# A change to a kernel

A Trainium2 kernel in raw Bass. Each change is traced through the code before it is run; then its result is given, and at the end why.

## The inputs

From the reference program:

~~~python
D_MODEL = 1024
BATCH = 1
SEQ = 512
DEPTH = 1
ATTN_WIDTH = D_MODEL // 2
ATTN_HEAD_DIM = 64
ATTN_QK_DIM = ATTN_HEAD_DIM // 2
ATTN_HEADS = ATTN_WIDTH // ATTN_HEAD_DIM
POOL_WIDTH = D_MODEL // 4
POOL_WINDOWS = (2, 4, 8, 16)
POOL_GROUPS = len(POOL_WINDOWS)
POOL_GROUP_DIM = POOL_WIDTH // POOL_GROUPS
CONV_WIDTH = D_MODEL // 4
CONV_GROUPS = 4
CONV_K = 3
MIX_WIDTH = ATTN_WIDTH + POOL_WIDTH + CONV_WIDTH
IN_WIDTH = 3 * ATTN_WIDTH + POOL_WIDTH + 3 * CONV_WIDTH
D_FF = ((8 * D_MODEL // 3 + 255) // 256) * 256
Q_BLOCK = 128
EPS = 1e-6
HEAD_DIM = 64
NA_HEADS = 8
NB_HEADS = 8
NB_KV_HEADS = 2
GRID_W = 64
NA_KH_MAX = 8
NA_KW = 16
WIN = 128
BLOCK = 128
ROPE_THETA = 10000.0
D_FF_2 = 2816
WIDTH_A = NA_HEADS * HEAD_DIM
WIDTH_BQ = NB_HEADS * HEAD_DIM
WIDTH_BKV = NB_KV_HEADS * HEAD_DIM
D_IN = 3 * WIDTH_A + WIDTH_BQ + 2 * WIDTH_BKV + 2 * D_MODEL
_drawn_inputs = setup_inputs
def setup_inputs(seed=0):
    out = dict(first_inputs(seed))
    for name, value in second_inputs(seed + 1).items():
        if name != "x":
            out[name + "_2"] = value
    return out
def setup_inputs(seed=0):
    import zlib
    import numpy as np
    out = dict(_drawn_inputs(seed))
    spreads = {}
    factors = {'lambda_q1': 8.0,
     'lambda_k1': 8.0,
     'lambda_q2': 5.505,
     'lambda_k2': 8.0,
     'ffn1_norm_2': 6.576,
     'mix_norm_2': 8.0,
     'na_rpb_2': 8.0,
     'sink_logit_2': 8.0,
     'ffn2_norm_2': 19.583,
     'final_norm_2': 7.539}
    for name, (base, spread) in spreads.items():
        noise = np.random.default_rng([zlib.crc32(name.encode()), seed]).standard_normal(out[name].shape)
        drawn = base * np.exp(spread * noise) if base else spread * noise
        out[name] = __import__('jax').numpy.asarray(drawn.astype(out[name].dtype))
    for name, factor in factors.items():
        out[name] = (out[name] * factor).astype(out[name].dtype)
    return out
~~~

## The kernel

This version passes the check below. Parts that the changes do not touch are left out, as marked.

~~~python
from contextlib import ExitStack, contextmanager
import concourse.bass as bass
import numpy as np
from concourse import mybir
P = 128
T = 512
D = 1024
KD = D // P
TT = T // P
FF = 2816
KF = FF // P
HALF = KF // 2
H = 8
DQ1 = 32
DH = 64
# ... lines 16 to 23 left out
KIND = [0, 1, 1, 2]
# ... lines 25 to 37 left out
ROW_OF, _at = {}, 0
for _name, _rows in VECTORS:
    ROW_OF[_name] = _at
# ... lines 41 to 44 left out
def constants():
# ... lines 46 to 60 left out
    half = DH // 2
# ... lines 62 to 79 left out
def repeat(eng, times, slopes):
    before = [(c, c.n, s) for c, s in slopes]
    with eng.Fori(0, times) as i:
        for c, _, s in before:
            c.i, c.slope = i, s
        yield i
    for c, n, s in before:
        assert c.n - n == s, (c.n - n, s)
        c.n, c.i = n + s * times, None
def program(nc, ins, out):
    ctx = ExitStack()
    with ctx:
        def sem(name):
            return ctx.enter_context(nc.semaphore(name))
        BASE = 16512
        LINE, PAGE = 64, 2048
        END = nc.sbuf_usable_end
        area = {"at": BASE}
        def place(name, shape, dt=F32, at=None):
            size = int(np.prod(shape[1:])) * BYTES
            size += -size % LINE
            where = area["at"] if at is None else at
            if at is None:
                area["at"] += size
                assert area["at"] <= END, (name, area["at"], END)
            return nc.alloc_sbuf_tensor_at(name, list(shape), dt, offset=where)
# ... lines 106 to 113 left out
        ident = place("ident", [P, P])
        turn_m = place("turn_m", [P, P])
        rows = place("rows", [P, P])
        vcol = place("vcol", [P, P])
# ... lines 118 to 123 left out
        rcol = place("rcol", [P, 16])
# ... lines 125 to 129 left out
        rsub = place("rsub", [P, 32])
        ms2 = place("ms2", [P, 4])
        area["at"] += -area["at"] % PAGE
        x = place("x_res", [P, KD, T])
# ... lines 134 to 139 stand in the diff
        w_lo = place("w_lo", [P, 2, HALF * P], F32R)
        sub8 = place("sub8", [P, 4])
        lamrow = place("lamrow", [P, 200])
        area["at"] += -area["at"] % PAGE
        acc = place("acc", [P, 2, T])
        sq = place("sq", [P, 2, 2, T])
        rs = place("rs", [P, T])
        rs_half = place("rs_half", [P, T])
        rs_fin = place("rs_fin", [P, T])
        OVER = area["at"]
        BIG_SIZE = 2 * KF * T * BYTES
        BIG = END - BIG_SIZE
        BIG -= BIG % PAGE
        BIG_END = BIG + BIG_SIZE
        eps = small[:, 0:1]
        mean_d = small[:, 1:2]
# ... lines 156 to 160 left out
        (hid_hi, hid_lo), _ = region(BIG, BIG_END, [("hid_hi", [P, KF, T], F32R), ("hid_lo", [P, KF, T], F32R)])
        (t_gate, t_silu, t_hid), _ = region(OVER, BIG, [(n, [P, T], F32) for n in ("t_gate", "t_silu", "t_hid")])
# ... lines 163 to 193 left out
        ya_lo = place("ya_lo", [P, 4, T], F32R, BIG2 + size4)
        m_hi = place("m_hi", [P, KD, T], F32R, BIG2 + 2 * size4)
        yb_hi = place("yb_hi", [P, 4, T], F32R, BIG2 + 4 * size4)
# ... lines 197 to 203 stand in the diff
        near_rows = nc.dram_tensor("near_rows", (P, H * DR * SPAN), F32, kind="Internal").ap()
        v_rows = nc.dram_tensor("v_rows", (T, T), F32, kind="Internal").ap()
        S_V, S_Q0, S_MIX1 = 0, 4, 6
        S_SIDE, S_OUT1 = 20, 28
        S_GU = [36, 96, 206]
        S_DN = [80, 140, 250]
# ... lines 210 to 237 left out
        filled = [sem(f"bank_filled{b}") for b in range(8)]
        emptied = [sem(f"bank_emptied{b}") for b in range(8)]
# ... lines 240 to 248 left out
        squared, summed = sem("squared"), sem("summed")
        cols_set, scale_set, root2 = sem("cols_set"), sem("scale_set"), sem("root2")
# ... lines 251 to 253 left out
        x_new = sem("x_new")
# ... lines 255 to 258 left out
        o_final, tok_set = sem("o_final"), [sem("tok_set0"), sem("tok_set1")]
        scored2, summed2, branch_set, t_set = sem("scored2"), sem("summed2"), sem("branch_set"), sem("t_set")
        dve_step, pool_step = sem("dve_step"), sem("pool_step")
        SQUARES = {"out1": 0, "down0": 8, "down1": 24, "out2": 32, "down2": 40}
        NEW_X = {"out1": 0, "down0": 8, "down1": 16, "out2": 24, "down2": 32}
        SUM0 = 2
        GEN = {"proj1": 0, "y": 1, "ffn0": 2, "ffn1": 3, "mix2": 4, "ffn2": 5}
        bank, before, full, free_at = {}, {}, {}, {}
        last_turn, n_full, n_free = {}, [0] * 8, [0] * 8
        def plan(name, b, complete=None, read=None):
            if complete is None:
                n_full[b] += 1
                complete = (filled[b], n_full[b])
            if read is None:
                n_free[b] += 1
                read = (emptied[b], n_free[b])
            bank[name], before[name], full[name], free_at[name] = b, last_turn.get(b), complete, read
            last_turn[b] = name
        def plan_slab(name, b, s, read=None):
# ... lines 278 to 309 left out
        def plan_scale(name, nth, two=False):
            plan(("sum", name), 6)
            if name == "ffn0":
                plan(("scale", name), 7, read=(scaled_x, KD))
            elif two:
                plan(("scale", name), 7)
                plan(("scale2", name), 6, read=(scale_set, nth))
            else:
                plan(("scale", name), 7, read=(scale_set, nth))
        def plan_ffn(f):
            for n in range(KF):
                m, s = KF * f + n + 1, S_GU[f] + 2 * n
                plan_slab(("gate", f, n), 4 if n == 0 else 0, s, (gate_scaled, m - KF) if f else (gate_act, m))
# ... lines 323 to 329 stand in the diff
            plan_slab(("out1", n), 4 + n % 2, S_OUT1 + n, (x_new, NEW_X["out1"] + n + 1))
        plan_scale("ffn0", 0)
        plan_ffn(0)
        plan_scale("ffn1", 1, two=True)
# ... lines 334 to 339 left out
        plan("kb_turn", 6)
# ... lines 341 to 346 left out
        for u in range(UN2):
            for j in range(2):
                plan(("s2", u, j), 2 * (u % 2) + j)
                plan(("t2", u, j), 4 + j)
        for g in range(UN2 // 4):
            plan(("o2", g), 6)
        for s_ in range(S_MIX2 + 1, S_MERGE):
            plan_slab(("slab", s_), 7, s_)
        for n in range(KD):
            plan_slab(("gb", n), 0, S_MERGE + 2 * n, (sb_set, n + 1))
            plan(("a", n), 1, read=(branch_set, 2 * n + 1))
            plan_slab(("b", n), 2, S_MERGE + 2 * n + 1, (branch_set, 2 * n + 2))
        for n in range(KD):
# ... lines 360 to 370 stand in the diff
        def slot_of(n, i=None, step=1):
            return bass.ds(n if i is None else i * step + n, 1)
        N_CONSTS = 16
# ... lines 374 to 394 left out
        def wait_filled(eng, name, n=None, i=None, step=1):
            key = name if n is None else (*name, n)
            s_, v = full[key]
            if i is not None:
                v = along(lambda m: full[(*name, m)][1], n, i, step)
            eng.wait_ge(s_, v)
            return bank[key]
        def wait_emptied(eng, name):
            eng.wait_ge(*free_at[name])
# ... lines 404 to 415 left out
        def _(pe):
            def bank_of(name):
                return bank[name]
            def take(name, n=None, i=None, step=1):
                key = name if n is None else (*name, n)
                if i is not None:
                    key = (*name, n)
                    assert before[key] == (*name, n - step)
                    pe.wait_ge(free_at[key][0], along(lambda m: free_at[(*name, m)][1], n - step, i, step))
                elif before[key] is not None:
                    pe.wait_ge(*free_at[before[key]])
                return bank[key]
# ... lines 428 to 433 left out
            def await_slab(s, i=None, step=1):
                pe.wait_ge(w_ready, s + 1 if i is None else i * step + s + 1)
            def chunk(o, s, js, xs, ready=None, start=True, stop=True):
                last = None
                for n, (j, (b_hi, b_lo)) in enumerate(zip(js, xs)):
                    if ready is not None:
                        pe.wait_ge(ready[0], ready[1] + n + 1)
                    w = tile(s, j)
                    last = three(o, *w, b_hi, b_lo, start and n == 0, stop and n == len(js) - 1)
                return last
# ... lines 444 to 542 left out
            for t in range(UN1 + 1):
# ... lines 544 to 581 left out
                if u >= 0 and u % 2:
# ... lines 583 to 597 left out
                    last.then_inc(filled[b], 1)
# ... lines 599 to 604 left out
            sub_sums(3).then_inc(filled[b], 1)
            side_chunk(5)
            pe.wait_ge(sub_scaled, 1)
            for c in range(4):
# ... lines 609 to 614 left out
                last.then_inc(filled[b], 1)
                if c < 2:
                    side_chunk(6 + c)
            for n in range(KD):
                await_slab(S_OUT1 + n)
                b = take(("out1", n))
                chunk(psum[:, b, :], S_OUT1 + n, range(4), hs[0:4], (h_ready, 8 * GEN["y"] + 4)).then_inc(w_used, 1)
            def out_proj(key, s0, xs, js, ready):
                def two(n0, i=None):
                    for n in (n0, n0 + 1):
                        await_slab(s0 + n, i, 2)
                        b = take((key,), n, i, 2)
                        chunk(psum[:, b, :], s0 + n, js, xs, ready).then_inc(w_used, 1)
# ... lines 628 to 633 left out
            def token_sums(name, phase, kinds=1):
                pe.wait_ge(summed, SUM0 + SQUARES[phase] + KD * kinds)
                b = take(("sum", name))
                for m in range(kinds):
                    for i in range(TT):
                        last = pe.matmul(psum[:, b, 4 * m + i:4 * m + i + 1], acc[:, m, P * i:P * i + P], mean_d,
                                         start=True, stop=True)
                last.then_inc(filled[b], 1)
            def spread(key, col, ready):
                pe.wait_ge(cols_set, ready)
# ... lines 644 to 647 left out
                last.then_inc(filled[b], 1)
            pe.wait_ge(*free_at[("sub", 3)])
            b = take(("sum", "ffn0"))
            for part_, ready in ((acc[:, 0, :], (summed, SUM0 + KD - 1)), (sq[:, 1, 0, :], (squared, KD))):
# ... lines 652 to 654 left out
                for i in range(TT):
                    last = pe.matmul(psum[:, b, i:i + 1], part_[:, P * i:P * i + P], mean_d,
                                     start=ready[0] is summed and i == 0, stop=ready[0] is squared, skip_group_check=True)
            last.then_inc(filled[b], 1)
            warm(6)
            spread(("scale", "ffn0"), 4, 1)
            warm(20)
            def ffn(f, sums, spreads):
                s0 = S_GU[f]
                h0 = 8 * GEN[f"ffn{f}"]
                def pair(n, i=None):
                    for key, sl in (("gate", 0), ("up", 1)):
                        await_slab(s0 + 2 * n + sl, i, 2)
                        b = take((key, f), n, i)
# ... lines 669 to 676 stand in the diff
                            b = take(("down", f), n, i, 2) if half == 0 else bank_of(("down", f, n))
                            ks = range(HALF * half, HALF * half + HALF)
                            chunk(psum[:, b, :], s, range(HALF), [(hid_hi[:, k, :], hid_lo[:, k, :]) for k in ks],
                                  (hid_ready, KF * f + HALF * half), half == 0, half == 1).then_inc(w_used, 1)
                def first_pair():
                    for n, key in enumerate(("gate", "up")):
                        await_slab(s0 + n)
                        take((key, 0, 0))
                    for k, n in sorted(((k, n) for k in range(KD) for n in range(2)), key=lambda p: p[0] + 2.5 * p[1]):
                        key = ("gate", "up")[n]
                        pe.wait_ge(h_ready, h0 + k + 1)
                        last = three(psum[:, bank_of((key, 0, 0)), :], *tile(s0 + n, k), *hs[k], k == 0, k == KD - 1)
# ... lines 689 to 694 left out
                pair(1)
                with repeat(pe, KF - 2, []) as i:
                    pair(2, i)
# ... lines 698 to 705 stand in the diff
                spread(("scale2", "ffn1"), 4, 3)
            ffn(1, lambda: token_sums("ffn1", "down0", 2), spreads_ffn1)
            for s in range(S_PROJ2, S_PROJ2 + 4):
                await_slab(s)
                for i in range(TT):
                    b = take(("va", i)) if s == S_PROJ2 else i
                    for j in range(2):
                        k = 2 * (s - S_PROJ2) + j
                        pe.wait_ge(h_ready, 8 * GEN["mix2"] + k + 1)
                        ts = slice(P * i, P * i + P)
                        ws = slice(T * j, T * j + T)
# ... lines 717 to 724 left out
            await_slab(s)
# ... lines 726 to 732 left out
            def rope_turn(name, src, n):
# ... lines 734 to 736 left out
                pe.matmul(psum[:, b, :], turn_m[:, :], src, start=True, stop=True).then_inc(filled[b], 1)
# ... lines 738 to 744 left out
            def weigh_values(g):
# ... lines 746 to 762 left out
                last.then_inc(filled[b], 1)
            for t in range(UN2 + 2):
                if t < UN2:
# ... lines 766 to 774 left out
                    for j in range(2):
# ... lines 776 to 783 left out
                        pe.matmul(psum[:, b, 0:width2(t)], q_, k_, start=True, stop=True).then_inc(filled[b], 1)
# ... lines 785 to 795 left out
                if 0 <= u < UN2:
                    for j in range(2):
# ... lines 798 to 802 left out
                        last.then_inc(filled[b], 1)
            wait_emptied(pe, ("o2", UN2 // 4 - 1))
            ab = [(ya_hi[:, k, :], ya_lo[:, k, :]) for k in range(4)], [(yb_hi[:, k, :], yb_lo[:, k, :]) for k in range(4)]
            def gates(n, i=None):
                await_slab(S_MERGE + 2 * n, i, 2)
                b = take(("gb",), n, i)
                chunk(psum[:, b, :], S_MERGE, range(KD), hs).then_inc(w_used, 1)
                await_slab(S_MERGE + 2 * n + 1, i, 2)
                b = take(("a",), n, i)
                chunk(psum[:, b, :], S_MERGE + 1, range(0, 4), ab[0]).then_inc(filled[b], 1)
                b = take(("b",), n, i)
                chunk(psum[:, b, :], S_MERGE + 1, range(4, 8), ab[1]).then_inc(w_used, 1)
            gates(0)
            with repeat(pe, KD - 1, []) as i:
# ... lines 817 to 832 stand in the diff
                sp.dma_start(x_tok[:, i, :], ins["x"][0, P * i:P * i + P, :]).then_inc(x_landed, 16)
            def ada_half(h):
                for k in range(KD):
                    dst, src = (v.rearrange("p (m d) -> p m d", m=2)[:, :, T * h:T * h + T]
                                for v in (ada_w[:, k, :], ins["w_ada"][0, P * k:P * k + P, 0:2 * D]))
# ... lines 838 to 872 left out
            def ffn(f, w_gate, w_up, w_down):
# ... lines 874 to 878 left out
                down = w_down.rearrange("(k p) n -> p k n", p=P)
# ... lines 880 to 928 left out
        def _(act):
# ... lines 930 to 991 left out
            def exps(t, j):
# ... lines 993 to 995 left out
                for m in range(2):
                    at = 2 * j + m
                    act.activation(p1[:, t % 2, j, m, :], p1[:, t % 2, j, m, :], ACT.Exp,
                                   bias=quad[:, t % 2, 4 + at:5 + at], scale=-(2.0 ** -(2 * c + j + 1)),
# ... lines 1000 to 1070 left out
            for c in range(4):
                split_high(S_SIDE + 6 + c)
                act.wait_ge(y_set, c + 1)
                act.activation(h_hi[:, c, :], k1[:, c, :], ACT.Identity).then_inc(h_high, 1)
            def wait_summed(phase, n, i, kinds=1):
                v = SUM0 + SQUARES[phase] + kinds * (n - 1)
                act.wait_ge(summed, v if i is None else i * 2 * kinds + v)
            def square(n, i, m=0, scale=1.0):
                act.activation(sq[:, n % 2, m, :], x[:, slot_of(n, i, 2), :], ACT.Square, scale=scale).then_inc(squared, 1)
            def col_of(name, n, i, step):
                return vcol[:, slot_of(ROW_OF[name] + n, i, step)]
            def wait_new(phase, n, i, step):
                v = NEW_X[phase] + n + 1
                act.wait_ge(x_new, v if i is None else i * step + v)
# ... lines 1085 to 1093 left out
            def out_chunks(phase, s0, col):
                def pair(n0, i=None):
                    for n in (n0, n0 + 1):
                        wait_summed(phase, n, i)
                        split_high(s0 + n + 1, i, 2)
                        wait_new(phase, n, i, 2)
# ... lines 1100 to 1104 left out
            def root(name):
                b = wait_filled(act, ("sum", name))
                act.activation(rcol[:, 0:4], psum[:, b, 0:4], ACT.Sqrt, bias=eps).then_inc(emptied[b], 1)
# ... lines 1108 to 1114 left out
            def ffn(f, between, down, last=False):
                s0 = S_GU[f]
                def pair(n, i=None):
# ... lines 1118 to 1125 left out
                    else:
                        v = KF * (f - 1) + n + 1
                        act.wait_ge(gate_scaled, v if i is None else i + v)
                        act.activation(t_silu[:, :], t_gate[:, :], ACT.Silu).then_inc(gate_act, 1)
# ... lines 1130 to 1133 left out
                    act.activation(hid_hi[:, slot_of(n, i), :], t_hid[:, :], ACT.Identity).then_inc(hid_high, 1)
                pair(0)
                with repeat(act, KF - 2, []) as i:
                    pair(1, i)
                pair(KF - 1)
                def down_pair(n0, i=None):
                    for n in (n0, n0 + 1):
                        s = S_DN[f] + 2 * n
                        wait_summed(f"down{f}", n, i, 2 if f == 0 else 1)
# ... lines 1143 to 1152 stand in the diff
                square(n, i)
                square(n, i, 1, col_of("g_final", n, i, 2))
            ffn(0, lambda: None, down0)
            def scale_ffn1():
                b = wait_filled(act, ("sum", "ffn1"))
                act.activation(ms2[:, :], psum[:, b, 4:8], ACT.Identity)
                root("ffn1")
                act.wait_ge(root2, 1)
                act.activation(rcol[:, 0:4], rcol[:, 12:16], ACT.Sqrt, bias=eps).then_inc(root2, 1)
# ... lines 1162 to 1170 left out
            act.wait_ge(cols_set, 4)
            for i in range(TT):
                b = wait_filled(act, ("va", i))
                act.activation(va[:, i, :], psum[:, b, :], ACT.Identity, scale=rcol[:, 4 + i:5 + i]).then_inc(emptied[b], 1)
# ... lines 1175 to 1178 left out
            last.then_inc(emptied[b], 1)
            for s in range(S_QB, S_QB + 5):
                split_high(s)
            for t in range(UN2 + 3):
                if t < UN2:
# ... lines 1184 to 1187 left out
                    for j in range(2):
                        if not windowed:
                            wait_emptied(act, ("s2", t, j))
                        act.activation(p2[:, t % 2, j, 0:w], p2[:, t % 2, j, 0:w], ACT.Exp, bias=st[:, j:j + 1],
                                       scale=-1.0, accum_out=st[:, 2 + j:3 + j]).then_inc(expd2, 1)
# ... lines 1193 to 1195 left out
                if 0 <= u < UN2:
                    for j in range(2):
# ... lines 1198 to 1202 left out
                        last.then_inc(emptied[b], 1)
# ... lines 1204 to 1212 left out
            def gates(n, i=None):
# ... lines 1214 to 1220 left out
                act.activation(m_hi[:, slot_of(n, i), :], t_m[:, :], ACT.Identity).then_inc(m_high, 1)
            split_high(S_MERGE + 1)
            with repeat(act, KD - 1, []) as i:
# ... lines 1224 to 1226 left out
            def down2(n, i):
                wait_new("down2", n, i, 2)
                square(n, i)
# ... lines 1230 to 1241 stand in the diff
            def done(ins_):
                ins_.then_inc(dve_step, 1)
                steps.n += 1
                dve.wait_ge(dve_step, steps.now())
            for at, value in ((cact_wide[:, :, :], 0.0), (eps, EPS), (mean_d, 1.0 / D), (one_col, 1.0), (small[0:DH, 12:13], 1.0 / DH),
# ... lines 1247 to 1250 left out
            for k in range(KD):
                if k == 4:
                    b = wait_filled(dve, "vectors")
                    dve.tensor_copy(vcol[:, 0:N_ROWS], psum[:, b, 0:N_ROWS]).then_inc(emptied[b], 1)
                b = wait_filled(dve, ("x", k))
                dve.tensor_copy(x[:, k, :], psum[:, b, :]).then_inc(emptied[b], 1)
            wait_emptied(dve, "vectors")
            dve.wait_ge(x_root, 1)
            dve.reciprocal(rcol[:, 8:12], rcol[:, 4:8]).then_inc(x_normed, 1)
            def mod_group(j, n):
                b = wait_filled(dve, ("mod", j))
                dve.tensor_tensor(modc[:, KD * j:KD * j + n], psum[:, b, 0:n], vcol[:, KD * j:KD * j + n], ALU.add)\
                   .then_inc(emptied[b], 1)
                wait_emptied(dve, ("mod", j))
            def mod_scale(dst, at, g):
                dve.scalar_tensor_tensor(out=dst[:, :], in0=modc[:, at:at + KD], scalar=1.0,
                                         in1=vcol[:, ROW_OF[g]:ROW_OF[g] + KD], op0=ALU.add, op1=ALU.mult).then_inc(mod_set, 1)
            def mod_step(r):
# ... lines 1269 to 1275 left out
                else:
                    dve.wait_ge(mod_added, r)
                    dve.scalar_tensor_tensor(out=mod_acc, in0=row, scalar=cact[:, k:k + 1], in1=mod_acc, op0=ALU.mult,
                                             op1=ALU.add).then_inc(mod_added, 1)
# ... lines 1280 to 1284 left out
            def first_half(h):
                b = wait_filled(dve, ("rows", h))
                dve.tensor_copy(mod_rows[:, 2 * P * h:2 * P * h + 2 * P], psum[:, b, 0:2 * P]).then_inc(emptied[b], 1)
# ... lines 1288 to 1290 left out
                dve.tensor_tensor(modc[:, SC1 + 4 * h:SC1 + 4 * h + 4], psum[:, b, 4:8],
                                  vcol[:, SC1 + 4 * h:SC1 + 4 * h + 4], ALU.add).then_inc(emptied[b], 1)
                wait_emptied(dve, ("mod0", h))
                g = ROW_OF["g_mix"] + 4 * h
                dve.scalar_tensor_tensor(out=scale1[:, 4 * h:4 * h + 4], in0=modc[:, SC1 + 4 * h:SC1 + 4 * h + 4],
                                         scalar=1.0, in1=vcol[:, g:g + 4], op0=ALU.add, op1=ALU.mult).then_inc(mod_set, 1)
# ... lines 1297 to 1470 left out
            def token_scale(name):
                wait_emptied(dve, ("sum", name))
                dve.reciprocal(rcol[:, 4:8], rcol[:, 0:4]).then_inc(cols_set, 1)
            def take_scale(name, s):
                split_low(s)
                b = wait_filled(dve, ("scale", name))
                dve.tensor_copy(rs[:, :], psum[:, b, :]).then_inc(scale_set, 1)
                dve.wait_ge(*free_at[("scale", name)])
# ... lines 1479 to 1482 left out
            b = wait_filled(dve, ("scale", "ffn0"))
            for k in range(KD + 1):
# ... lines 1485 to 1489 left out
                if k:
# ... lines 1491 to 1493 left out
                    dve.scalar_tensor_tensor(out=h_lo[:, j, :], in0=x_scaled[:, j % 4, :],
                                             scalar=modc[:, SH2 + j:SH2 + j + 1], in1=h_hi[:, j, :].bitcast(F32),
                                             op0=ALU.add, op1=ALU.subtract).then_inc(h_ready, 1)
            def ffn(f, between, before_down, down, last=False):
                s0 = S_GU[f]
                def pair(n, i=None):
# ... lines 1500 to 1503 left out
                    if f:
                        b = wait_filled(dve, ("gate", f), n, i)
                        dve.tensor_tensor(t_gate[:, :], psum[:, b, :], rs[:, :], ALU.mult).then_inc(gate_scaled, 1)
# ... lines 1507 to 1518 left out
                if f == 0:
# ... lines 1520 to 1522 left out
                    with repeat(dve, KF - 2 - KD, []) as i:
                        pair(1 + KD, i)
                else:
                    with repeat(dve, KF - 2, []) as i:
# ... lines 1527 to 1529 left out
                def down_pair(n0, i=None):
                    for n in (n0, n0 + 1):
                        s = S_DN[f] + 2 * n
# ... lines 1533 to 1539 stand in the diff
            def down0(n, i):
                add_gated(("down", 0), "down0", n, i, GT2)
                next_low("down0", GEN["ffn1"], n, i, gff[:, slot_of(n, i, 2)])
            ffn(0, lambda: None, lambda: mod_group(GT2 // KD, KD), down0)
            def scale_ffn1():
                wait_emptied(dve, ("sum", "ffn1"))
                dve.reciprocal(rcol[:, 8:12], rcol[:, 0:4]).then_inc(cols_set, 1)
                dve.wait_ge(cols_set, 2)
                done(dve.tensor_tensor(rcol[:, 12:16], ms2[:, :], rcol[:, 8:12], ALU.mult))
                dve.tensor_tensor(rcol[:, 12:16], rcol[:, 12:16], rcol[:, 8:12], ALU.mult).then_inc(root2, 1)
                dve.wait_ge(root2, 2)
                done(dve.reciprocal(rcol[:, 4:8], rcol[:, 0:4]))
                dve.tensor_tensor(rcol[:, 4:8], rcol[:, 4:8], rcol[:, 8:12], ALU.mult).then_inc(cols_set, 1)
                split_low(S_GU[1] + 2)
                b = wait_filled(dve, ("scale", "ffn1"))
                dve.tensor_copy(rs_fin[:, :], psum[:, b, :]).then_inc(emptied[b], 1)
# ... lines 1556 to 1559 left out
            def add_scaled(name, phase, n, i):
                b = wait_filled(dve, name, n, i, 2)
                at = slot_of(n, i, 2)
                dve.tensor_tensor(t_gate[:, :], psum[:, b, :], rs_half[:, :], ALU.mult).then_inc(t_set, 1)
                v = {"down1": 0, "down2": KD}[phase] + n + 1
                dve.wait_ge(t_set, v if i is None else i * 2 + v)
                dve.tensor_tensor(x[:, at, :], t_gate[:, :], x[:, at, :], ALU.add).then_inc(x_new, 1)
                wait_new(phase, n, i, 2)
# ... lines 1568 to 1580 left out
            def embed(name, dst):
                b = wait_filled(dve, name)
                dve.tensor_tensor(z_t, psum[:, b, :], sin_sb[:, :], ALU.mult).then_inc(emptied[b], 1)
                done(dve.tensor_tensor(z_c, dst, cos_sb[:, :], ALU.mult))
                wait_emptied(dve, name)
                dve.tensor_tensor(dst, z_t, z_c, ALU.add).then_inc(roped, 1)
# ... lines 1587 to 1602 left out
            for t in range(UN2 + 3):
                if t >= 2 and t % 2 == 0 and t <= UN2:
                    j = t // 2 - 1
                    b = wait_filled(dve, ("slab", S_MIX2 + j))
                    if j < 8 and j % 2 == 0:
                        dve.tensor_tensor(in_blocks(qa[:, j // 2, :]), in_rows(psum[:, b, :]), in_rows(rs_q), ALU.mult)                           .then_inc(emptied[b], 1)
# ... lines 1609 to 1614 left out
                if 0 <= u < UN2:
# ... lines 1616 to 1620 left out
                    dve.reciprocal(st[:, 6:8], st[:, 2:4]).then_inc(recip2, 1)
# ... lines 1622 to 1625 left out
                if t < UN2:
# ... lines 1627 to 1630 left out
                    for j in range(2):
# ... lines 1632 to 1634 left out
                        if windowed:
                            off = P * (kts[0] - (i - 1))
                            bias = band[:, off:off + w]
                        else:
                            bias = near[:, c % 2, j, KIND[i], :]
                        dve.tensor_tensor_reduce(p2[:, t % 2, j, 0:w], psum[:, b, 0:w], bias, 1.0, 3e38, ALU.add, ALU.min,
                                                 st[:, j:j + 1]).then_inc(emptied[b], 1)
                    if windowed:
# ... lines 1643 to 1646 left out
                        dve.tensor_tensor(st[:, 8:10], st[:, 0:2], sink[:, c:c + 5:4], ALU.add).then_inc(scored2, 1)
# ... lines 1648 to 1651 left out
                if t == UN2 + 2 or t >= 7 and t % 4 == 3:
# ... lines 1653 to 1655 left out
                    if g < 4:
                        dve.tensor_tensor(yb_lo[:, g, :], psum[:, b, :], yb_hi[:, g, :].bitcast(F32), ALU.subtract)\
                           .then_inc(emptied[b], 1)
                    else:
                        dve.tensor_tensor(in_rows(ya_lo[:, g - 4, :]), in_blocks(psum[:, b, :]),
                                          in_rows(ya_hi[:, g - 4, :].bitcast(F32)), ALU.subtract).then_inc(emptied[b], 1)
            def merge(n, i=None):
# ... lines 1663 to 1672 left out
                dve.tensor_tensor(t_m[:, :], t_sa[:, :], t_sb[:, :], ALU.add).then_inc(merged, 1)
# ... lines 1674 to 1683 left out
            with repeat(dve, KD // 2, []) as i:
                for n in range(2):
# ... lines 1686 to 1688 left out
                    dve.tensor_tensor(x[:, at, :], psum[:, b:b + 1, :], x[:, at, :], ALU.add).then_inc(x_new, 1)
                    wait_new("out2", n, i, 2)
                    next_low("out2", GEN["ffn2"], n, i, col_of("ffn2_norm_2", n, i, 2))
            def scale_ffn2():
# ... lines 1693 to 1704 stand in the diff
            def done(ins_):
                ins_.then_inc(pool_step, 1)
                steps.n += 1
# ... lines 1708 to 1718 left out
            def window_sum(dst, src, reach, lo, hi):
                left, right = (1, 0) if reach == 0 else (reach, reach)
                done(pool.tensor_tensor(dst[:, lo:hi], src[:, lo - left:hi - left], src[:, lo + right:hi + right], ALU.add))
            for c, dst in ((1, pool_t), (0, pool_d)):
# ... lines 1723 to 1728 left out
                    window_sum(sb_, sa_, 4, 8, T + 8)
                for half in range(2):
                    r = slice(DH * half, DH * half + DH)
# ... lines 1732 to 1745 stand in the diff
                            pool.wait_ge(squared, i * 2 * kinds + v)
                            pool.tensor_tensor(acc[:, m, :], acc[:, m, :], sq[:, n, m, :], ALU.add).then_inc(summed, 1)
                            pool.wait_ge(summed, i * 2 * kinds + v + SUM0)
            wait_filled(pool, ("mod", SC2 // KD))
            pool.memset(acc[:, 0, :], 0.0).then_inc(summed, SUM0)
            pool.wait_ge(summed, SUM0)
            for n in range(KD - 1):
                pool.wait_ge(squared, n + 1)
                pool.tensor_tensor(acc[:, 0, :], acc[:, 0, :], sq[:, n % 2, 0, :], ALU.add).then_inc(summed, 1)
                pool.wait_ge(summed, SUM0 + n + 1)
            wait_filled(pool, ("sum", "ffn0"))
# ... lines 1757 to 1772 left out
            pool.wait_ge(x_new, NEW_X["down1"] + KD)
# ... lines 1774 to 1780 left out
            for c in range(4):
# ... lines 1782 to 1795 left out
                if c == 1:
                    for i in range(TT):
                        wait_emptied(pool, ("va", i))
                    pool.dma_start(v_rows.rearrange("(i p) d -> p i d", p=P), va[:, :, :]).then_inc(v_stored, 16)
                    pool.wait_ge(v_stored, 16)
                    pool.wait_ge(w_ready, S_QB + 4)
                    for r in range(ROWS):
# ... lines 1803 to 1809 stand in the diff
    vectors = {name for name, _ in VECTORS}
    arrays = {}
    for name, a in inputs.items():
        a = np.asarray(a)
# ... lines 1814 to 1827 left out
~~~

## The check

Each version is built for the chip and then run in the instruction-level simulator with its race detector on. The run must end, and the outputs must be finite and agree with the reference within bounds. A version can fail by a data race, a semaphore race, a deadlock, NaN or inf, wrong values, a read of memory that it has not written, or a refusal by the build. The simulator fills memory that was never written with NaN and refuses most reads of bytes that still belong to an earlier tile.

## Change 1, to the kernel above

~~~diff
--- before.py
+++ after.py
@@ -134,6 +134,7 @@
         x_tok = place("x_tok", [P, TT, D], at=area["at"])
         o_scaled = place("o_scaled", [P, KD, T], at=area["at"])
         h_hi = place("h_hi", [P, KD, T], F32R)
+        H_AT = area["at"]
         h_lo = place("h_lo", [P, KD, T], F32R)
         w_raw = place("w_raw", [P, 2, HALF * P])
         w_hi = place("w_hi", [P, 2, HALF * P], F32R)
@@ -197,7 +198,7 @@
         va = place("va", [P, TT, T], F32, ZA_AT)
         (m_lo, t_sa, t_sb, t_m), _ = region(NEAR_AT, ZA_AT, [
             ("m_lo", [P, KD, T], F32R), *((n, [P, T], F32) for n in ("t_sa", "t_sb", "t_m"))])
-        o_tok = place("o_tok", [P, TT, D], at=BIG)
+        o_tok = place("o_tok", [P, TT, D], at=H_AT)
         psum = ctx.enter_context(nc.psum_tensor("psum", [P, 8, T], F32))
         n_rpb = ins["rpb"].shape[0]
         rpb_rows = nc.dram_tensor("rpb_rows", (COLS + 1, n_rpb), F32, kind="Internal").ap()
@@ -323,7 +324,7 @@
                 plan_slab(("up", f, n), 5 if n == 0 else 1, s + 1, (hid_set, m))
             if f == 0:
                 plan(("mod", GT2 // KD), 7)
-            for n in range(KD):
+            for n in range(KD if f < 2 else KD - 1):
                 plan_slab(("down", f, n), 2 + n % 2, S_DN[f] + 2 * n + 1,
                           (t_set, KD * (f - 1) + n + 1) if f else (x_new, NEW_X["down0"] + n + 1))
         for n in range(KD):
@@ -360,11 +361,12 @@
             plan_slab(("out2", n), 4 + n % 2, S_OUT2 + n, (x_new, NEW_X["out2"] + n + 1))
         plan_scale("ffn2", 3)
         plan_ffn(2)
-        for i in range(TT):
-            if i == TT - 1:
-                plan(("sum", "last"), 6)
+        for g in range(2):
+            plan(("last", g), 3 - g, read=(t_set, 2 * KD + g))
+            plan(("sum", "last", g), 6)
+        for i, banks in enumerate(((0, 1), (4, 5), (7, 0), (1, 4))):
             for half in range(2):
-                plan(("fin", i, half), 2 * i + half)
+                plan(("fin", i, half), banks[half], read=(tok_set[half], i + 1))
         def along(value, n, i=None, step=1):
             v = value(n)
             return v if i is None else i * (value(n + step) - v) + v
@@ -669,8 +671,8 @@
                         chunk(psum[:, b, :], s0 + sl, range(KD), hs, (h_ready, h0)).then_inc(w_used, 1)
                         if n == 0:
                             (sums, spreads)[sl]()
-                def down_pair(n0, i=None):
-                    for n in (n0, n0 + 1):
+                def down_pair(n0, i=None, only=2):
+                    for n in range(n0, n0 + only):
                         for half in range(2):
                             s = S_DN[f] + 2 * n + half
                             await_slab(s, i, 4)
@@ -698,8 +700,10 @@
                 if f == 0:
                     mod_columns(GT2 // KD)
                 down_pair(0)
-                with repeat(pe, KD // 2 - 1, []) as i:
+                with repeat(pe, KD // 2 - 1 if f < 2 else KD // 2 - 2, []) as i:
                     down_pair(2, i)
+                if f == 2:
+                    down_pair(KD - 2, only=1)
             ffn(0, None, None)
             def spreads_ffn1():
                 spread(("scale", "ffn1"), 8, 2)
@@ -817,16 +821,48 @@
                 gates(1, i)
             out_proj("out2", S_OUT2, [(m_hi[:, k, :], m_lo[:, k, :]) for k in range(KD)], range(KD), (m_ready, 0))
             ffn(2, lambda: token_sums("ffn2", "out2"), lambda: spread(("scale", "ffn2"), 4, 5))
-            for i in range(TT):
-                if i == TT - 1:
-                    token_sums("last", "down2")
-                for half in range(2):
-                    b = take(("fin", i, half))
-                    for k in range(4):
-                        kk = 4 * half + k
-                        pe.wait_ge(o_final, kk + 1)
-                        last = pe.transpose(psum[:, b, P * k:P * k + P], o_scaled[:, kk, P * i:P * i + P], ident[:, :])
+            def last_half(g, half):
+                s, at = S_DN[2] + 2 * (KD - 1) + half, slice(2 * P * g, 2 * P * g + 2 * P)
+                await_slab(s)
+                b = take(("last", g)) if half == 0 else bank_of(("last", g))
+                xs = [(hid_hi[:, k, at], hid_lo[:, k, at]) for k in range(HALF * half, HALF * half + HALF)]
+                last = chunk(psum[:, b, 0:2 * P], s, range(HALF), xs, None, half == 0, half == 1)
+                if half == 1:
                     last.then_inc(filled[b], 1)
+            def last_turn(i, ks):
+                for k in ks:
+                    half = k // 4
+                    b = take(("fin", i, half)) if k % 4 == 0 else bank_of(("fin", i, half))
+                    pe.wait_ge(o_final, k + 1 + (k == KD - 1 and i >= 2))
+                    last = pe.transpose(psum[:, b, P * (k % 4):P * (k % 4) + P], o_scaled[:, k, P * i:P * i + P], ident[:, :])
+                    if k % 4 == 3:
+                        last.then_inc(filled[b], 1)
+            def last_sums(g):
+                b = take(("sum", "last", g))
+                pe.wait_ge(summed, SUM0 + SQUARES["down2"] + KD - 1)
+                for i in (2 * g, 2 * g + 1):
+                    pe.matmul(psum[:, b, i:i + 1], acc[:, 0, P * i:P * i + P], mean_d, start=i == 2 * g, stop=False,
+                              skip_group_check=True)
+                pe.wait_ge(squared, SQUARES["down2"] + KD + g)
+                for i in (2 * g, 2 * g + 1):
+                    last = pe.matmul(psum[:, b, i:i + 1], sq[:, 1, 0, P * i:P * i + P], mean_d, start=False, stop=True,
+                                     skip_group_check=True)
+                last.then_inc(filled[b], 1)
+            last_half(0, 0)
+            last_half(0, 1)
+            last_turn(0, range(KD - 1))
+            last_turn(1, range(KD - 1))
+            last_half(1, 0)
+            last_sums(0)
+            last_turn(0, [KD - 1])
+            last_turn(1, [KD - 1])
+            last_turn(2, range(4))
+            last_half(1, 1)
+            last_turn(2, range(4, KD - 1))
+            last_turn(3, range(KD - 1))
+            last_sums(1)
+            last_turn(2, [KD - 1])
+            last_turn(3, [KD - 1])
         @block.sync
         def _(sp):
             for i in range(TT):
@@ -1143,10 +1179,28 @@
                         split_high(s + 1, i, 4)
                         if not (last and n == KD - 1):
                             split_high(s + 2, i, 4)
-                        down(n, i)
+                            down(n, i)
                 with repeat(act, KD // 2 - 1, []) as i:
                     down_pair(0, i)
                 down_pair(KD - 2)
+                if last:
+                    last_block()
+            def last_block():
+                for g in range(2):
+                    at = slice(2 * P * g, 2 * P * g + 2 * P)
+                    act.wait_ge(x_new, NEW_X["down2"] + KD + g)
+                    act.activation(sq[:, 1, 0, at], x[:, KD - 1, at], ACT.Square).then_inc(squared, 1)
+                    c = ROW_OF["final_norm_2"] + KD - 1
+                    act.activation(o_scaled[:, KD - 1, at], x[:, KD - 1, at], ACT.Identity, scale=vcol[:, c:c + 1])\
+                       .then_inc(o_final, 1)
+                    b = wait_filled(act, ("sum", "last", g))
+                    act.activation(rcol[:, 2 * g:2 * g + 2], psum[:, b, 2 * g:2 * g + 2], ACT.Sqrt, bias=eps)\
+                       .then_inc(emptied[b], 1)
+                    act.wait_ge(cols_set, 6 + g)
+                    for i in (2 * g, 2 * g + 1):
+                        b = wait_filled(act, ("fin", i, 0))
+                        act.activation(o_tok[:, i, 0:T], psum[:, b, :], ACT.Identity, scale=rcol[:, 4 + i:5 + i])\
+                           .then_inc(tok_set[0], 1)
             def down0(n, i):
                 wait_new("down0", n, i, 2)
                 next_h(n, i, 2, gff[:, slot_of(n, i, 2)])
@@ -1230,12 +1284,6 @@
                 act.activation(o_scaled[:, slot_of(n, i, 2), :], x[:, slot_of(n, i, 2), :], ACT.Identity,
                                scale=col_of("final_norm_2", n, i, 2)).then_inc(o_final, 1)
             ffn(2, lambda: root("ffn2"), down2, last=True)
-            root("last")
-            act.wait_ge(cols_set, 6)
-            for i in range(TT):
-                b = wait_filled(act, ("fin", i, 0))
-                act.activation(o_tok[:, i, 0:T], psum[:, b, :], ACT.Identity, scale=rcol[:, 4 + i:5 + i])\
-                   .then_inc(tok_set[0], 1)
         @block.vector
         def _(dve):
             steps = Count()
@@ -1533,7 +1581,7 @@
                         split_low(s + 1, i, 4)
                         if not (last and n == KD - 1):
                             split_low(s + 2, i, 4)
-                        down(n, i)
+                            down(n, i)
                 with repeat(dve, KD // 2 - 1, [(steps, 2 if f == 1 else 0)]) as i:
                     down_pair(0, i)
                 down_pair(KD - 2)
@@ -1693,12 +1741,19 @@
                 token_scale("ffn2")
                 take_scale("ffn2", S_GU[2] + 2)
             ffn(2, scale_ffn2, lambda: None, lambda n, i: add_scaled(("down", 2), "down2", n, i), last=True)
-            token_scale("last")
-            dve.wait_ge(cols_set, 6)
-            for i in range(TT):
-                b = wait_filled(dve, ("fin", i, 1))
-                dve.tensor_scalar(o_tok[:, i, T:D], psum[:, b, :], rcol[:, 4 + i:5 + i], None, ALU.mult)\
-                   .then_inc(tok_set[1], 1)
+            for g in range(2):
+                at = slice(2 * P * g, 2 * P * g + 2 * P)
+                b = wait_filled(dve, ("last", g))
+                dve.tensor_tensor(t_gate[:, at], psum[:, b, 0:2 * P], rs_half[:, at], ALU.mult).then_inc(t_set, 1)
+                dve.wait_ge(t_set, 2 * KD + g)
+                dve.tensor_tensor(x[:, KD - 1, at], t_gate[:, at], x[:, KD - 1, at], ALU.add).then_inc(x_new, 1)
+                wait_emptied(dve, ("sum", "last", g))
+                dve.reciprocal(rcol[:, 4 + 2 * g:6 + 2 * g], rcol[:, 2 * g:2 * g + 2]).then_inc(cols_set, 1)
+                dve.wait_ge(cols_set, 6 + g)
+                for i in (2 * g, 2 * g + 1):
+                    b = wait_filled(dve, ("fin", i, 1))
+                    dve.tensor_scalar(o_tok[:, i, T:D], psum[:, b, :], rcol[:, 4 + i:5 + i], None, ALU.mult)\
+                       .then_inc(tok_set[1], 1)
         @block.gpsimd
         def _(pool):
             steps = Count()
@@ -1732,14 +1787,14 @@
                     done(pool.tensor_tensor(dst[r, :], pool_s[r, half, 8:8 + T], count_sb[c][r, :], ALU.mult))
                 pool.tensor_tensor(dst[:, :], dst[:, :], pool_u[:, 8:8 + T], ALU.subtract).then_inc(pooled, 1)
                 pool.wait_ge(pooled, 2 - c)
-            def sums(phase, clear, kinds=1):
+            def sums(phase, clear, kinds=1, odd=0):
                 if clear:
                     wait_filled(pool, ("sum", clear))
                     done(pool.memset(acc[:, 0:kinds, :], 0.0))
                 else:
                     pool.memset(acc[:, 0:kinds, :], 0.0).then_inc(summed, 1)
                     pool.wait_ge(summed, SUM0 + SQUARES[phase])
-                with repeat(pool, KD // 2, []) as i:
+                with repeat(pool, KD // 2 - odd, []) as i:
                     for n in range(2):
                         for m in range(kinds):
                             v = SQUARES[phase] + kinds * n + m + 1
@@ -1803,7 +1858,9 @@
                         src = bass.AP(tensor=v_rows.tensor, offset=GRID * r * T, ap=[[T, COLS], [COLS // 2 * T, 7], [1, T]])
                         pool.dma_start(vp[COLS * r:COLS * r + COLS, :, :], src).then_inc(vp_landed, 16)
             sums("out2", "mix2")
-            sums("down2", "ffn2")
+            sums("down2", "ffn2", odd=1)
+            pool.wait_ge(squared, SQUARES["down2"] + KD - 1)
+            pool.tensor_tensor(acc[:, 0, :], acc[:, 0, :], sq[:, 0, 0, :], ALU.add).then_inc(summed, 1)
 def kernel(**inputs):
     from concourse import bacc
     from concourse.bass_utils import run_bass_kernel_spmd
~~~

### Trace

1. The hunks in order.
- `H_AT`: names the address after `h_hi`, where `h_lo` is placed.
- `o_tok`: moves from `BIG` to `H_AT`.
- `plan_ffn`: for f=2, `down` is planned for n=0..6 only.
- Tail plan: `("last",g)` on banks 3 and 2, `("sum","last",g)` on bank 6, `fin` on (0,1),(4,5),(7,0),(1,4), freed by `tok_set`.
- PE `down_pair` gains `only`; its repeat is shortened for f=2.
- PE tail: `last_half`, `last_turn`, `last_sums`, eleven calls.
- ACT: `down` skipped for n=7; `last_block`; old tail removed.
- DVE: `down` skipped for n=7; new two-trip tail.
- Pool: `odd=1`, three trips plus one add.

2. Does `o_tok` hit live bytes? It is 4·1024·4 = 16384 bytes per partition; `h_lo` is 8·512·4 = 16384 bytes at the same start, so it fits exactly. `h_lo` is last read by the PE in the ffn2 gate/up pairs. Writers of `o_tok` wait on `filled` of a `fin` bank, raised by PE transposes issued after those matmuls; the PE skill page states that MATMULs complete in program order. DVE's writes of `h_lo` precede the PE's `h_ready` waits. The move is needed, since `last_half(1, ...)` reads `hid_hi`/`hid_lo` at `BIG` after tokens 0..255 are being finished. `o_scaled` still lies on `h_hi`, also dead. Closed.

3. Loops over `down` in ffn2. PE: `down_pair(0)` gives n=0,1; repeat of 4-2=2 trips gives 2,3 and 4,5; `down_pair(6, only=1)` gives 6. `take` in the loop asserts `before[key] == (*name, n-2)`: banks 2+n%2, so it holds for n=2,3. ACT and DVE: three trips give 0..5, then `down_pair(6)` gives n=6 and n=7, where only the waits and splits happen. `along` touches names up to n=3 in the loop, so the missing ("down",2,7) is never looked up.

4. Slabs. `S_DN[2]` = 250, so n=7 uses 264 and 265. Slab 264 is split as `s+2` at n=6, slab 265 as `s+1` at n=7, on both ACT and DVE, before the skip. Could 265 overwrite something needed? Its buffer had 263, used by `down(2,6)` half 1, which still does `.then_inc(w_used, 1)`. `last_half` does not increment `w_used`; who waits for it? No slab is split after 265, by `if not (last and n == KD - 1)`, and the loader's list is not extended. So 264 and 265 stay resident in the two buffers through all four `last_half` calls. `await_slab(264)` waits `w_ready` 265, reached by the split at n=6. Closed.

5. `ready=None` in `last_half`: who ordered `hid`? `down(2,0)` waited `hid_ready` for all 22 slots on the same engine. Closed.

6. Banks of `last`. ("last",0) takes bank 3 after `down(2,5)`, free at `t_set` 8+6=14; ("last",1) takes bank 2 after `down(2,6)`, free at 15. DVE raises `t_set` to 9..15 for n=0..6, then 16 and 17; its waits are `2*KD+g` = 16, 17. Half 0 of g=1 is left open in bank 2 while the PE works in 6, 0, 1, 4, 5, 7. A `first_mm` clears only its own bank, as the Trainium skill's PSUM page says, so half 1 with start False accumulates properly.

7. `x_new`: `NEW_X["down2"]`=32, after n=6 it is 39, then 40 and 41. ACT waits 40+g. `squared`: 40+7=47 after n=6, then 48, 49. Pool waits 47 for its extra add and PE waits 48+g. `summed`: base 42 at down2; pool's three trips raise it to 48, the extra add to 49; PE waits 2+40+7=49. The extra add reads `sq[:,0,0,:]`, parity of n=6, and the loop's last wait (48) covers the previous write of `acc`. All agree.

8. `sq[:,1,0,at]` was slot n=5. Is it free for ACT? `wait_summed("down2",7)` waits 2+40+6=48, which is the add of n=5. For g=1 ACT writes columns 256..511, while the PE at g=0 reads columns 0..255. Disjoint.

9. `last_sums`: for g=0, column 0 with start True clears the bank's bits, column 1 with start False overwrites on a clear bit, then the `sq` products add. For g=1, columns 2,3 likewise; the clear does not destroy data, and `take` waits `emptied[6]` from ACT's Sqrt on columns 0,1. No PE write meets that ACT read. Each column thus gets acc (n=0..6) plus block 7.

10. `o_final`: 7 from n=0..6, 8 and 9 from `last_block`. Turns wait k+1, and 9 for k=7 with i=2,3; tokens 0,1 need columns 0..255 only, hence 8. Right.

11. `fin` banks. fin(0,*) follow gate/up (2,21) in 0,1; fin(1,*) follow gate/up (2,0) in 4,5; fin(2,0) follows the ffn2 scale in 7; all freed long ago. fin(2,1) in bank 0 waits `tok_set[0]`≥1, fin(3,0) in bank 1 waits `tok_set[1]`≥1, fin(3,1) in bank 4 waits `tok_set[0]`≥2: each names the engine that actually reads the preceding turn (half 0 ACT, half 1 DVE). Fill counts per bank go in plan order, and the PE fills in that order.

12. Can the tail deadlock? DVE g=0 needs `last` 0, filled first, giving `t_set` 16 and `x_new` 40. ACT then squares (48) and sets `o_final` 8. PE, past the k<7 turns and `last_half(1,0)` (`t_set` 15), runs `last_sums(0)`. ACT roots, DVE makes `cols_set` 6, ACT takes fin(0,0) and fin(1,0), filled earlier at k=3. PE turns k=7 of 0 and 1, so DVE takes fin(0,1) and fin(1,1). PE's `last_turn(2, range(4))` waits no new reader; `last_half(1,1)` follows; `last_turn(2, 4..6)` needs `tok_set[0]` 1; `last_turn(3)` needs `tok_set[1]` 1 and `tok_set[0]` 2. All were supplied in g=0. DVE g=1 uses `last` 1; ACT gives 49 and 9; `last_sums(1)`, roots, `cols_set` 7, final turns and copies follow. No cycle.

13. `rcol`: DVE's reciprocals write 4:6 then 6:8 after `wait_emptied`; readers wait 6+g, DVE included. `cols_set` stood at 5 from ffn2. The g=1 Sqrt writes 2:4, disjoint from DVE's g=0 read of 0:2. `t_gate` was last read by the n=6 add, whose completion DVE awaited in `wait_new`; g=1 writes the other half. Operands: PSUM is read by DVE or ACT only, one PSUM input each; the pool add is all SBUF.

14. The output stores (sp lines 880 to 928) are left out; `tok_set` still counts 1..4 in token order per half, as before.

15. Nothing stands as a fault. The riskiest access is the `o_tok` write over `h_lo` together with the reuse of bank 0 by fin(2,1); `take`'s wait on `(tok_set[half], i + 1)` of the preceding turn and the `filled` wait before each `o_tok` write close them. The forecast is that the version passes.

Verdict before the run: it passes the check (chance of passing: 88 in 100).

### Result

The version passed the check. It also gave the right result on a Trainium2 chip.

## Why change 1 passed

A near version failed with a data race:

~~~text
RaceCondition: Single-core race (core 0)
WRITE(o_tok_133) without proper synchronization with prior op READ(o_scaled_69) which is PE instruction #7590, but this WRITE is only synchronized with PE instructions through #7587.
Prior Instruction I-5426 :  PE Matmult wait:S[o_final]>=1 out=[dt.float32@psum_set+3584:[[4096, 128], [1, 128]]] in=[dt.float32@ident_49_set:[[128, 128], [1, 128]], dt.float32@o_scaled_69_set+256:[[4096, 128], [1, 128]]] start_tensor_calc=True stop_tensor_calc=True is_transpose=True tile_size=(128, 128) tile_position=(0, 0) 
[cut]
~~~

From that version to this one:

~~~diff
--- before.py
+++ after.py
@@ -134,6 +134,6 @@
         x_tok = place("x_tok", [P, TT, D], at=area["at"])
         o_scaled = place("o_scaled", [P, KD, T], at=area["at"])
+        h_hi = place("h_hi", [P, KD, T], F32R)
         H_AT = area["at"]
-        h_hi = place("h_hi", [P, KD, T], F32R)
         h_lo = place("h_lo", [P, KD, T], F32R)
         w_raw = place("w_raw", [P, 2, HALF * P])
~~~

The easiest place to break was the new home of `o_tok`. `x_tok` and `o_scaled` are placed with `at=area["at"]`, which does not advance the area, so `o_scaled` and `h_hi` start at one address and both take 8·512·4 = 16384 bytes. In this version `H_AT = area["at"]` stands after `h_hi`, so `o_tok` (4·1024·4 = 16384 bytes) covers `h_lo` exactly and leaves `o_scaled` alone. `h_lo` is dead by then: its last readers are the ffn2 gate and up matmuls.

The near version takes `H_AT` one line earlier, so `o_tok` lies on `o_scaled`. The message's reader waits `o_final` ≥ 1, reads `o_scaled` at +256 and writes PSUM at +3584 = 7·512. That is `last_turn(2, range(4))` at k = 0, bank 7. The writer is likely ACT's `o_tok[:, 0, 0:T]`, the same 2048 bytes as `o_scaled[:, 0, :]`. ACT then knows of the PE only through `last_sums(0)`, which precedes the two k = 7 turns and this transpose. The rule, from code and message: finished tokens must not be written over bytes that later turns still read.

The trace in hindsight. The forecast was right. Step 2 decided it: `o_tok` fits `h_lo` exactly while "`o_scaled` still lies on `h_hi`". It never asked outright whether early token writes could meet the later turns' reads of `o_scaled`, though its addresses answer that.

Step 1 is false in "eleven calls": the PE tail makes fifteen. Step 6 is false in "the PE works in 6, 0, 1, 4, 5, 7": between the two halves of g=1 it writes banks 6, 1, 5 and 7 only. The conclusion there stands, since bank 2 is not among them. Step 2's reason in "The move is needed" does not hold on the printed lines: with `hid_hi` laid first at `BIG`, `o_tok` there would cover only its slots 0..7, `last_half(1, 1)` reads slots 11..21, and `last_half(1, 0)` precedes `last_sums(0)`, for which every `o_tok` write waits through the roots and `cols_set`.

Steps 4 and 14 leaned on left-out loader and store lines; the passing run settles those doubts for the simulator, and the right result was also seen on the chip.

To carry over. When an output buffer is moved so that it can be written before the last reads of its source finish, work out its address against every buffer placed with `at=area["at"]` and check that it misses the source still being read.
